# A change to a kernel

A Trainium2 kernel in raw Bass. Each change is traced through the code before it is run; then its result is given, and at the end why.

## The inputs

From the reference program:

~~~python
D_MODEL = 2048
BATCH = 1
SEQ = 256
DEPTH = 1
HEAD_DIM = 128
N_MIX_HEADS = D_MODEL // HEAD_DIM
A_HEADS = N_MIX_HEADS // 4
B_HEADS = (N_MIX_HEADS - A_HEADS) // 2
C_HEADS = N_MIX_HEADS - A_HEADS - B_HEADS
A_DK = HEAD_DIM
A_DV = HEAD_DIM
A_W = A_HEADS * A_DK
B_W = B_HEADS * HEAD_DIM
C_W = C_HEADS * HEAD_DIM
MIX_W = A_W + B_W + C_W
IN_SPLITS = [A_W, A_W, A_W, A_W, B_W, B_W, B_W, B_HEADS, C_W, C_W, C_W]
IN_COLS = sum(IN_SPLITS)
A_CHUNK = 64
B_Q_BLOCK = 128
C_BLOCK = 256
C_TOPK = 3
C_Q_BLOCK = 64
D_FF = 5632
CONV_W = 3
PLE_DIM = 256
EPS = 1e-6
TINY = 1e-30
NEG = -1e30
MIX_WIDTH = D_MODEL
BLOCK = 128
SWA_HEADS = 16
SWA_KV_HEADS = 2
SWA_HEAD_DIM = 64
SWA_GROUP = SWA_HEADS // SWA_KV_HEADS
WINDOW = 128
REL_BUCKETS = 32
REL_MAX_DIST = 128
MLA_HEADS = 8
MLA_Q_RANK = 384
MLA_KV_RANK = 128
MLA_NOPE_DIM = 128
MLA_ROPE_DIM = 64
MLA_V_DIM = 128
MLA_QK_DIM = MLA_NOPE_DIM + MLA_ROPE_DIM
ROPE_THETA = 10000.0
D_FF_2 = 4 * D_MODEL
OFF_SWA_Q = 0
def setup_inputs(seed=0):
    out = dict(first_inputs(seed))
    for name, value in second_inputs(seed + 1).items():
        if name != "x":
            out[name + "_2"] = value
    return out
def setup_inputs(seed=0):
    import zlib
    import numpy as np
    out = dict(_drawn_inputs(seed))
    spreads = {}
    factors = {'attn_norm': 3.946,
     'fox_bf': 4.395,
     'hgrn_onorm': 8.0,
     'fox_qnorm': 8.0,
     'fox_knorm': 8.0,
     'moba_qnorm': 8.0,
     'moba_knorm': 8.0,
     'ffn_norm': 4.233,
     'conv_b': 8.0,
     'ple_norm': 64.0,
     'b_mod_2': 5.096,
     'attn_norm_g_2': 8.0,
     'swa_sinks_2': 200.0,
     'rel_bias_2': 12.301,
     'mla_q_norm_g_2': 31.587,
     'mla_kv_norm_g_2': 38.469,
     'mlp_norm_g_2': 22.836,
     'final_norm_g_2': 21.845}
    for name, (base, spread) in spreads.items():
        noise = np.random.default_rng([zlib.crc32(name.encode()), seed]).standard_normal(out[name].shape)
        drawn = base * np.exp(spread * noise) if base else spread * noise
        out[name] = __import__('jax').numpy.asarray(drawn.astype(out[name].dtype))
    for name, factor in factors.items():
        out[name] = (out[name] * factor).astype(out[name].dtype)
    return out
~~~

## The kernel

This version passes the check below. Parts that the changes do not touch are left out, as marked.

~~~python
from contextlib import ExitStack
import numpy as np
import concourse.bass as bass
from concourse import mybir
F32 = mybir.dt.float32
F32R = mybir.dt.float32r
ACT = mybir.ActivationFunctionType
ALU = mybir.AluOpType
AX = mybir.AxisListType
P = 128
T = 256
DM = 2048
KB = DM // P
EPS = 1e-6
TINY = 1e-30
NEG = -1e30
HD = 128
A_H, B_H, C_H = 4, 6, 6
D_FF = 5632
D_FF2 = 8192
SWA_H, SWA_D, SWA_KV = 16, 64, 2
MLA_H, MLA_N, MLA_R = 8, 128, 64
MLA_QR, MLA_KVR = 384, 128
REL = 32
LVL = [1, 2, 4, 8, 16, 32, 64]
LN_SPLIT = 2.0 ** -40
SLOPES = [float(np.float32(2.0) ** np.float32(-8.0 * (i + 1) / C_H)) for i in range(C_H)]
CH = 8
# ... lines 29 to 31 left out
U_A, U_B, U_C = 16, 19, 18
U_OUT = 8
U_FFN1 = 3 * D_FF // P
U_PLEP, U_PLEG = 2, 16
U_IN2 = 16
U_UQ, U_UKV = 3, 2
U_FFN2 = 2 * D_FF2 // P
UNITS = U_A + U_B + U_C + 2 * U_OUT + U_FFN1 + U_PLEP + U_PLEG + U_IN2 + U_UQ + U_UKV + 2 * U_OUT + U_FFN2
RAW = 4
HS = 4
LOOK = 3
NMOD = 2 * 6 * KB
MOD_SLOTS = 2
COLS = {}
# ... lines 46 to 52 left out
def stages(*names):
    return {n: i + 1 for i, n in enumerate(names)}
class Counts:
    def __init__(self, eng, **start):
        self.eng, self.n, self.i, self.per = eng, dict(start), None, {}
    def val(self, name, value):
        step = self.per.get(name, 0)
        return value + self.i * step if step else value
    def loop(self, times, body, **per):
        before = dict(self.n)
# ... lines 63 to 66 left out
        assert all(up[k] == per.get(k, 0) for k in up), (up, per)
# ... lines 68 to 78 stand in the diff
        base = [16512]
        def at(name, shape, off_kb, dt=F32):
            return nc.alloc_sbuf_tensor_at(name, shape, dt, offset=base[0] + int(off_kb * 1024))
# ... lines 82 to 86 left out
        modraw = at("modraw", [P, MOD_SLOTS, 1024], 64)
        cb = at("cb", [P, 2048], 72)
        tbias = at("tbias", [P, SWA_H, T], 64)
        x = at("x", [P, KB, T], 80)
        xs = at("xs", [P, KB, 2, T], 96, F32R)
# ... lines 92 to 98 stand in the diff
        ones = at("ones", [P, P], 181.5)
# ... lines 100 to 102 left out
        mod = at("mod", [P, 6 * KB], 185.75)
        modt = at("modt", [P, 3 * CH], 186.125)
        modp = at("modp", [P, NMOD], 186.25)
        gmod = at("gmod", [P, 2 * KB], 187)
# ... lines 107 to 111 left out
        sq = at("sq", [P, 2, 4, T], T0)
        rstd = at("rstd", [P, T], T0 + 9)
# ... lines 114 to 120 left out
        kq = at("kq", [P, A_H, T], T0 + 4)
        atd = at("atd", [P, 2, 512], T0 + 8)
        at01 = at("at01", [P, 512], T0 + 12)
        vtok = at("vtok", [P, 2, 512], T0 + 14)
# ... lines 125 to 134 left out
        cossin = at("cossin", [P, 2, T], T0 + 17)
        perm = at("perm", [P, P], T0 + 19)
        rtmp = at("rtmp", [P, 2, T], T0 + 3)
        relb = at("relb", [REL + 1, SWA_H], T0)
        oneh = at("oneh", [REL + 1, 384], T0 + 8.5)
        rrow = at("rrow", [SWA_H, 384], T0 + 10)
# ... lines 141 to 145 left out
        cv = at("cv", [P, 2, T], 166.25)
# ... lines 147 to 153 stand in the diff
        s_modl = [sem(f"mod_loaded{i}") for i in range(MOD_SLOTS)]
        s_modu, s_mod = sem("mod_used"), sem("mod_ready")
# ... lines 156 to 158 left out
        s_crow, s_cw, s_cb = map(sem, ("c_silu_ready", "c_silu_written", "c_spread"))
        s_x = [sem(f"x_loaded{g}") for g in range(4)]
        s_w0, s_const = sem("first_half_loaded"), sem("constants_loaded")
        s_hc, s_scl, s_tap = sem("low_half_copied"), sem("block_scaled"), sem("last_tap_ready")
        s_ones = sem("ones_ready")
# ... lines 164 to 166 left out
        s_ha, s_hv, s_hp = map(sem, ("hgrn_act", "hgrn_dve", "hgrn_pe"))
# ... lines 168 to 174 left out
        s_rl, s_rp, s_rr, s_rw, s_rb = map(sem, (
            "rel_loaded", "rel_rows_psum", "rel_rows_sbuf", "rel_rows_written", "bias_loaded"))
# ... lines 177 to 181 left out
        cols = lambda name: par[:, COLS[name][0]:COLS[name][0] + COLS[name][1]]
        col = lambda name, k=0: par[:, COLS[name][0] + k:COLS[name][0] + k + 1]
# ... lines 184 to 195 left out
        J_FOX, J_MOBA, J_SWA, J_MLA = 0, B_H, B_H + C_H, B_H + C_H + SWA_H
        J_END = J_MLA + MLA_H
        N_ATTN, N_FFN, N_PLE, N_ATTN2, N_MLP2, N_FINAL = range(6)
        XS = {}
# ... lines 200 to 217 left out
        XPAIR = [xs[:, k, :, :] for k in range(KB)]
# ... lines 219 to 221 left out
        SCALED = {"B": U_A, "C": U_A + U_B, "out": U_A + U_B + U_C,
                  "pleg": U_A + U_B + U_C + 2 * (D_FF // P)}
        hpairs = lambda buf, n=CH: [hs[:, buf, j, :, :] for j in range(n)]
        GAIN_XS = {N_ATTN: "attn", N_FFN: "ffn", N_PLE: "ple", N_ATTN2: "attn2", N_MLP2: "mlp2"}
# ... lines 226 to 232 stand in the diff
        IN2_HALVES = 2 * (U_IN2 + U_UQ + U_UKV)
        MLA_J = 5
        SQ_EIGHT, SQ_QUAD, SQ_PLE = 5, 3, 10
        SUM_EIGHT, SUM_QUAD, SUM_PLE = (9, 13), (7,), (14, 22, 30)
# ... lines 237 to 242 stand in the diff
        mla_steps = lambda i: share(MLA_H + JOB_LAG, i, MLA_J, 2 * U_OUT)
        qt = lambda t: slice(t * P, (t + 1) * P)
        into = lambda j, n: strip[:, 2 * B_H - 1 - j:2 * B_H - 1 - j + n]
        spread = lambda j, n: ident[0:n, j:j + 1].to_broadcast([n, P])
        part = lambda t: slice(P * t, P * (2 * t + 1))
# ... lines 248 to 265 left out
        def swa_job(h):
# ... lines 267 to 273 stand in the diff
            r = slice(MLA_R * (h % 2), MLA_R * (h % 2) + MLA_R)
            return dict(scores=lambda t: [(sec[:, QN + h, qt(t)], sec[:, KN + h, 0:keys(t)]),
                                          (sec[r, QR + h // 2, qt(t)], sec[r, KR, 0:keys(t)])],
                        bias=causal, scale=(MLA_N + MLA_R) ** -0.5, slope=None, sink=None,
# ... lines 278 to 310 left out
        def _(pool):
            pool.dma_start(crow[:, :], a["c"]).then_inc(s_c, 16)
            pool.wait_ge(s_raw[1], 16)
            for n in range(MOD_SLOTS):
                pool.dma_start(modraw[:, n, :], a["wmod"][n, :, :]).then_inc(s_modl[n], 16)
            pool.wait_ge(s_crow, 1)
# ... lines 317 to 323 stand in the diff
                                   a["wmod"][bass.ds(i * MOD_SLOTS + (MOD_SLOTS + n), 1), :, :]
                                   .rearrange("a p n -> p a n")).then_inc(s_modl[n], 16)
            pool.wait_ge(s_xs, XS["attn2"] + 16)
# ... lines 327 to 338 stand in the diff
        def _(pe):
            c = Counts(pe, h=0, b=0, hp=0)
            def unit(kind, src, xwait=None, between=None, joined=False):
# ... lines 342 to 371 left out
            def square_sums(n, g):
                pe.wait_ge(s_sqs, 4 * n + g + 1)
                nc.tensor.matmul(PS[4][:, 0:T], ones[:, :], sqs[:, g, :], start=g == 0, stop=g == 3).then_inc(s_ssq, 1)
# ... lines 375 to 402 left out
            def job_step(j0, make, n, j):
# ... lines 404 to 422 left out
                if 0 <= j - 2 < n:
# ... lines 424 to 427 left out
# ... lines 428 to 441 stand in the diff
                        qs = (kq[:, h, qt(t if lv < 128 else 1)] if lv else sec[:, S1 + h, qt(t)])
# ... lines 443 to 452 stand in the diff
                                                    ident[:, :])
# ... lines 454 to 460 stand in the diff
                        nc.tensor.matmul(o[:, q:q + P], vtok[:, 0, hc], atd[:, 0, hc], start=True, stop=True)
# ... lines 462 to 479 stand in the diff
                if 0 <= i - FOX_V < B_H // 2:
                    pe.wait_ge(s_scl, SCALED["C"])
# ... lines 482 to 499 left out
            def eights(name, between, n):
                for u in range(U_OUT):
                    unit("eight", XPAIR[0:8], XS[name] if u == 0 else None, lambda q: between(2 * u + q))
                for u in range(U_OUT):
                    unit("eight", XPAIR[8:16], XS[name] + 8 if u == 0 else None,
                         lambda q: early_sums(n, 2 * u + q, SUM_EIGHT))
            eights("mix", moba, N_FFN)
            def down(buf):
                c.n["hp"] += CH
                pe.wait_ge(s_h, c.val("hp", c.n["hp"]))
                for _ in range(KB // 2):
                    unit("eight", hpairs(buf))
# ... lines 512 to 518 stand in the diff
# ... lines 519 to 597 left out
            ups(XPAIR, name="mlp2")
# ... lines 599 to 609 left out
        def _(act):
# ... lines 611 to 625 left out
            def step(after=None, between=None, first=None, late=None):
                for q in range(2):
                    if first and q == 0:
                        first()
                    rnd(c.n["h"] + LOOK)
                    c.n["h"] += 1
                    if after and q == 0:
                        after()
                    if late and q == 1:
                        late()
                    if between:
                        between(q)
# ... lines 638 to 646 stand in the diff
            low_half_a = lambda: half_copy(tk_a)
# ... lines 648 to 666 left out
            def root(n):
                act.wait_ge(s_ssq, 4 * n + 4)
                nc.scalar.activation(RSTD[n][:, :], PS[4][:, 0:T], ACT.Sqrt, scale=1.0 / DM, bias=col("eps")).then_inc(s_rms, 1)
# ... lines 670 to 730 left out
            def entry(i):
                if i < 2:
                    squares(N_ATTN, 2 + i)
# ... lines 734 to 783 stand in the diff
                    act.wait_ge(s_hv, HV["done"])
                    act.wait_ge(s_scl, SCALED["C"])
# ... lines 786 to 833 left out
# ... lines 834 to 842 stand in the diff
                                     bias=cvp[:, 4 * j + 3:4 * j + 4]).then_inc(s_tap, 1)
            def gelu(j):
                c.n["g"] += 1
                act.wait_ge(s_conv, c.val("g", c.n["g"]))
                nc.scalar.activation(gel[:, j, :], cv[:, j % 2, :], ACT.Gelu_apprx_tanh).then_inc(s_gel, 1)
            def h_hi(buf, j):
                c.n["y"] += 1
# ... lines 850 to 864 stand in the diff
                         late=last if j == n - 1 else None if j else late)
            def hi_p():
                act.wait_ge(s_p, 16)
                for k in range(2):
                    nc.scalar.activation(XP[k][:, 0, :], pin[:, k, :], ACT.Copy).then_inc(s_yh, 1)
# ... lines 870 to 955 left out
            def mla(i):
                if i < MLA_H // 2:
                    v_copy(7, i)
# ... lines 959 to 964 stand in the diff
                    step((lambda: h_hi(buf, j - 1)) if j else first)
# ... lines 966 to 981 left out
        def _(dve):
            c = Counts(dve, h=0, b=0, c=0, m=0, g=0, y=0, l=0, t=0)
            def link(*ins):
                for i in ins:
                    i.then_inc(s_dch, 1)
                c.n["c"] += len(ins)
                dve.wait_ge(s_dch, c.val("c", c.n["c"]))
# ... lines 989 to 993 left out
            def half(before=None, after=None):
                if before:
                    dve.wait_ge(s_used, c.val("h", c.n["h"]))
                    before()
                sub(c.n["h"] + LOOK)
                if after:
                    after()
                c.n["h"] += 1
# ... lines 1002 to 1007 left out
            def take(dst):
                nc.vector.tensor_reduce(dst, bank()[:, :].rearrange("p (a t) -> p t a", a=2), AX.X, ALU.add
# ... lines 1010 to 1016 stand in the diff
                nc.vector.tensor_tensor(dst, tmp, by[:, :], ALU.mult).then_inc(s_scl, 1)
# ... lines 1018 to 1036 left out
            def mods(n, where=None):
                dst = modp if where is None else modt
                for j in range(n):
                    m = c.n["m"]
                    v = 16 * (m // 2 + 1)
                    dve.wait_ge(s_modl[m % 2], v + c.i * (8 * c.per["m"]) if c.per else v)
                    o = m if where is None else where + j
                    nc.vector.tensor_tensor_reduce(out=modraw[:, m % 2, :], in0=modraw[:, m % 2, :],
                                                   in1=cb[:, (m % 2) * 1024:(m % 2 + 1) * 1024],
# ... lines 1046 to 1055 stand in the diff
                def second(i):
                    if into_next and i:
                        lo_x(into_next, [i - 1])
                    early_adds(n, i, SQ_EIGHT + 1, 4)
                    mods(nmod * (i % 2))
                for part in range(2):
                    if part:
                        dve.wait_ge(s_oe, jobs_done)
                    for k in range(8 * part, 8 * part + 8):
                        lo(XS[name], k, mix[:, k, :])
                    for i in range(2 * U_OUT):
                        half((lambda: add_blocks([i - 1], gate)) if i else None,
                             after=lambda: (second(i) if part else between(i)))
                    tail(lambda: add_blocks([KB - 1], gate))
                if into_next:
                    lo_x(into_next, [KB - 1])
                square_adds(n, 3)
# ... lines 1073 to 1130 left out
                            m = nc.vector.scalar_tensor_tensor(prob[:, J % 3, part(t)], s, d["scale"], b, ALU.mult, ALU.add)
                        else:
                            m = nc.vector.scalar_tensor_tensor(prob[:, J % 3, part(t)], b, d["slope"], s, ALU.mult, ALU.add)
# ... lines 1134 to 1140 left out
                        m = nc.vector.tensor_scalar(stat(J, 0), stat(J, 3), d["sink"], -1.0, ALU.max, ALU.mult)
# ... lines 1142 to 1162 left out
            def entry(i):
                if i < 3:
                    square_adds(N_ATTN, i)
                if i == 2:
                    square_adds(N_ATTN, 3)
                if i == 3:
                    dve.wait_ge(s_cact, 1)
# ... lines 1170 to 1187 stand in the diff
                if lv < 64:
# ... lines 1189 to 1191 left out
                nc.vector.tensor_tensor(left(kq[:, :, :], lv), end, left(b, lv), ALU.subtract).then_inc(s_hv, 1)
# ... lines 1193 to 1203 left out
            def right(v, m):
# ... lines 1205 to 1212 stand in the diff
                    link(nc.vector.tensor_tensor(lbs, lbs, lbe, ALU.mult))
                    link(nc.vector.tensor_tensor(lbc, lbs, lbs, ALU.subtract))
# ... lines 1215 to 1253 stand in the diff
                    decays(k)
                if r == 1 and 0 <= k < len(LEVELS):
                    lv = LEVELS[k]
                    dve.wait_ge(s_ha, HA[f"exp{lv}"])
# ... lines 1258 to 1276 stand in the diff
            def fox(i):
                head_norm(0, S0, gsc[:, 0:1], cols("fk"), i)
                if i == FOX_V:
                    nc.vector.tensor_scalar(z, z, cols("bf")[0:B_H, :], None, ALU.add).then_inc(s_fv, 1)
# ... lines 1281 to 1295 left out
            def moba(i):
# ... lines 1297 to 1303 stand in the diff
                    dve.wait_ge(s_conv, c.val("g", c.n["g"] - 1))
                take_scaled(hg[:, q, 2:T + 2], tk, rstd)
            def conv(j):
                q, g = j % 2, c.n["g"]
                w = lambda i: cvp[:, 4 * j + i:4 * j + i + 1]
                dve.wait_ge(s_tap, c.val("g", g + 1))
                link(nc.vector.scalar_tensor_tensor(cv[:, q, :], hg[:, q, 1:T + 1], w(1), cv[:, q, :], ALU.mult, ALU.add))
                nc.vector.scalar_tensor_tensor(cv[:, q, :], hg[:, q, 0:T], w(0), cv[:, q, :], ALU.mult, ALU.add).then_inc(s_conv, 1)
                c.n["g"] += 1
# ... lines 1313 to 1323 left out
            def h_lo(buf, j):
                l = c.n["l"]
                dve.wait_ge(s_hh, c.val("l", l + 1))
# ... lines 1327 to 1329 left out
            def gates(n, first=None, lo_first=None, nmod=0, m0=None, rooted=None):
# ... lines 1331 to 1341 stand in the diff
            def units(n, ev, first=None, lo_first=None, h_lo_of=None, nmod=0, m0=None, last=None):
                for j in range(n):
                    half((lambda: ev(j - 1)) if j else first,
                         after=(lambda: h_lo_of(j - 1)) if j and h_lo_of else (lo_first if j == 0 else None))
# ... lines 1346 to 1396 left out
            def ple_add(j):
# ... lines 1398 to 1406 stand in the diff
                    rms_ready(N_PLE)
# ... lines 1408 to 1415 left out
                half((lambda: (ple_in(0), ple_in(1))) if j == 2 else None, after=lambda: ple_second(j))
# ... lines 1417 to 1432 stand in the diff
                    dve.wait_ge(s_hrms, 4)
                    link(nc.vector.reciprocal(hvr[:, :, :], hvr[:, :, :]))
                if i == LAT + 3:
# ... lines 1436 to 1440 left out
# ... lines 1441 to 1449 stand in the diff
# ... lines 1450 to 1493 left out
def kernel(**inputs):
# ... lines 1495 to 1500 left out
    def tiles(m):
        k, n = m.shape
        return m.reshape(k // P, P, n // P, P).transpose(2, 1, 0, 3)
    w = np.zeros((UNITS, P, 2, 8, P), f32)
    at = [0]
    def put(t, per_half):
        b, _, k, _ = t.shape
        if per_half == 0:
            w[at[0]:at[0] + b] = t.reshape(b, P, 2, 8, P)
            at[0] += b
        else:
            t = t.reshape(b // (2 * per_half), 2, per_half, P, k, P).transpose(0, 3, 1, 2, 4, 5)
            n = t.shape[0]
            w[at[0]:at[0] + n, :, :, 0:per_half * k] = t.reshape(n, P, 2, per_half * k, P)
            at[0] += n
# ... lines 1516 to 1522 stand in the diff
# ... lines 1523 to 1557 left out
    for name, key in (("attn", "attn_norm"), ("ffn", "ffn_norm"), ("ple", "ple_norm"), ("attn2", "attn_norm_g_2"),
                      ("mlp2", "mlp_norm_g_2"), ("final", "final_norm_g_2"), ("fq", "fox_qnorm"), ("fk", "fox_knorm"),
                      ("mq", "moba_qnorm"), ("mk", "moba_knorm"), ("onorm", "hgrn_onorm"), ("lb", "lb_logits"),
                      ("qn", "mla_q_norm_g_2"), ("kvn", "mla_kv_norm_g_2"), ("bmod", "b_mod_2")):
# ... lines 1562 to 1579 left out
    oneh = (np.arange(REL + 1)[:, None] == bucket[None, :]).astype(f32)
    rel = np.concatenate([i["rel_bias_2"], np.full((1, SWA_H), NEG, f32)], axis=0)
    half = MLA_R // 2
# ... lines 1583 to 1585 left out
    cossin = np.stack([np.cos(ang), sign * np.sin(ang)], axis=1).astype(f32)
    swap = np.where(np.arange(P) % MLA_R < half, np.arange(P) + half, np.arange(P) - half)
    perm = (np.arange(P)[:, None] == swap[None, :]).astype(f32)
    arrays = {
        "w": w.reshape(UNITS, P, 2048),
        "wmod": np.ascontiguousarray(i["w_mod_2"][0].T).reshape(6 * KB, P, 2, 1024).transpose(0, 2, 1, 3).reshape(NMOD, P, 1024),
# ... lines 1592 to 1598 stand in the diff
# ... lines 1599 to 1606 left out
~~~

## The check

Each version is built for the chip and then run in the instruction-level simulator with its race detector on. The run must end, and the outputs must be finite and agree with the reference within bounds. A version can fail by a data race, a semaphore race, a deadlock, NaN or inf, wrong values, a read of memory that it has not written, or a refusal by the build. The simulator fills memory that was never written with NaN and refuses most reads of bytes that still belong to an earlier tile.

## Change 1, to the kernel above

~~~diff
--- before.py
+++ after.py
@@ -68,11 +68,19 @@
         self.i, self.per = None, {}
         for k in up:
             self.n[k] = before[k] + times * up[k]
-HA = stages("exp_nf", "lb_exp", "vtok", "ln", "sig_q", "sig_g",
-            *[f"exp{m}" for m in LVL + [128]], "at01", "sq", "rms")
-HV = stages("lb_d", "ln_in", "w_free_q", "w_free_g", "silu_g",
-            *[x for m in LVL + [128] for x in (f"dec{m}", f"kq{m}")], "rstd", "done")
-HP = stages("vT", "lvl0", *[f"lvl{m}" for m in LVL + [128]], "o", "var", "rstd")
+H_EXP, H_REC, H_KEY, H_LNIN, H_LN, H_SCAN, H_SIGQ, H_SILUQ = 10, (12, 14), 16, 18, 19, 20, 22, 24
+H_V, H_LV, H_STEP, H_GATE = 26, 26, 4, 36
+H_END = H_LV + H_STEP * (len(LVL) + 1)
+def timed(*events):
+    return stages(*[n for _, n in sorted(events, key=lambda e: e[0])])
+HA = timed((H_EXP, "exp_nf"), (H_EXP, "lb_exp"), (H_LN, "ln"), (H_SIGQ, "sig_q"), (H_V + 1, "vtok"),
+           *[(H_LV + H_STEP * n + 1, f"exp{m}") for n, m in enumerate(LVL + [128])], (H_GATE, "sig_g"),
+           (H_END, "at01"), (H_END + 1, "sq"), (H_END + 2, "rms"))
+HV = timed((H_EXP, "lb_d"), (H_LNIN, "ln_in"), (H_SCAN, "w_free_q"), (H_SILUQ, "silu_q"),
+           *[(H_LV + H_STEP * n + d, f"{w}{m}") for n, m in enumerate(LVL + [128]) for d, w in ((0, "dec"), (1, "kq"))],
+           (H_GATE + 1, "silu_g"), (H_END + 2, "rstd"), (H_END + 3, "done"))
+HP = timed((H_V, "vT"), *[(H_LV + H_STEP * n, f"lvl{m}") for n, m in enumerate([0] + LVL + [128])],
+           (H_END + 1, "o"), (H_END + 2, "var"), (H_END + 3, "rstd"))
 def build(nc, a):
     ctx = ExitStack()
     with ctx:
@@ -92,7 +100,9 @@
         mix = at("mix", [P, KB, T], 128)
         xc = at("xc", [P, KB // 2, 2, T], 128, F32R)
         rstd_a = at("rstd_a", [P, T], 143)
-        tk_a = at("tk_a", [P, 2, T], 141)
+        tk_a = at("tk_a", [P, 3, T], 140)
+        cum = at("cum", [P, A_H, T], 132)
+        gsig = at("gsig", [P, A_H, T], 128)
         sec = at("sec", [P, 37, T], 144)
         S0, S1 = 0, 19
         ident = at("ident", [P, P], 181)
@@ -147,7 +157,7 @@
         gel = at("gel", [P, CH, T], 168.25)
         cvp = at("cvp", [P, 4 * CH], 176.25)
         PS = [ctx.enter_context(nc.psum_tensor(f"ps{i}", [P, 512], F32)) for i in range(8)]
-        rel_dram = nc.dram_tensor("rel_rows", [SWA_H, P, 384], F32, kind="Internal").ap()
+        rel_dram = nc.dram_tensor("rel_rows", [SWA_H, 384], F32, kind="Internal").ap()
         c_dram = nc.dram_tensor("c_silu", [KB, P], F32, kind="Internal").ap()
         s_raw = [sem(f"raw_loaded{i}") for i in range(RAW)]
         s_round, s_split, s_used, s_evac = map(sem, ("hi_rounded", "lo_ready", "half_used", "block_taken"))
@@ -226,7 +236,6 @@
         MOD_UNIT = 3
         JOB_LAG = 3
         LEVELS = LVL + [128]
-        LV0 = 10
         FOX_V, FOX_J, MOBA_N = 8, 13, 2 * U_C - 8
         MOBA_J = 1
         REL_AT, LAT, SWA_J = 5, 16, 20
@@ -237,6 +246,8 @@
         def share(n, i, first, end):
             i, m = i - first, end - first
             return range(n * i // m, n * (i + 1) // m) if 0 <= i < m else ()
+        IN2_MODS = 21
+        POOL_MODS = (NMOD - IN2_MODS) // 2 * 2
         fox_steps = lambda i: share(B_H + JOB_LAG, i, FOX_J, MOBA_N)
         moba_steps = lambda i: share(C_H + JOB_LAG, i, MOBA_J, 2 * U_OUT)
         swa_steps = lambda i: share(SWA_H + JOB_LAG, i, SWA_J, IN2_HALVES)
@@ -267,7 +278,7 @@
             r = slice(SWA_D * (h % 2), SWA_D * (h % 2) + SWA_D)
             kv = h // (SWA_H // SWA_KV)
             return dict(scores=lambda t: [(sec[r, SWA_Q + h // 2, qt(t)], sec[r, SWA_K + kv, 0:keys(t)])],
-                        bias=tbias[:, h, :], scale=SWA_D ** -0.5, slope=None, sink=col("sink", h),
+                        bias=tbias[:, h, ::-1], scale=SWA_D ** -0.5, slope=None, sink=col("sink", h),
                         v=[vt[:, 0, q * P + kv * SWA_D:q * P + (kv + 1) * SWA_D] for q in range(2)],
                         rows=r, out=mix[r, h // 2, :])
         def mla_job(h):
@@ -317,7 +328,7 @@
             pool.dma_start(c_dram, crow[:, :]).then_inc(s_cw, 16)
             pool.wait_ge(s_cw, 16)
             pool.dma_start(cb[:, :], bass.AP(tensor=c_dram.tensor, offset=0, ap=[[0, P], [1, KB * P]])).then_inc(s_cb, 16)
-            with pool.Fori(0, NMOD // MOD_SLOTS - 1) as i:
+            with pool.Fori(0, POOL_MODS // MOD_SLOTS - 1) as i:
                 for n in range(MOD_SLOTS):
                     pool.wait_ge(s_modu, i * MOD_SLOTS + n + 1)
                     pool.dma_start(modraw[:, n:n + 1, :],
@@ -327,12 +338,16 @@
             pool.wait_ge(s_mod, 1)
             pool.dma_start(relb[:, :], a["rel"]).then_inc(s_rl, 16)
             pool.dma_start(oneh[:, :], a["oneh"]).then_inc(s_rl, 16)
+            for m in range(POOL_MODS, NMOD):
+                pool.wait_ge(s_modu, m - MOD_SLOTS + 1)
+                pool.dma_start(modraw[:, m % MOD_SLOTS, :], a["wmod"][m, :, :]).then_inc(s_modl[m % MOD_SLOTS], 16)
             pool.wait_ge(s_rr, 1)
-            pool.dma_start(rel_dram, rrow[:, :].unsqueeze(1).to_broadcast([SWA_H, P, 384])).then_inc(s_rw, 16)
+            pool.dma_start(rel_dram, rrow[:, :]).then_inc(s_rw, 16)
             pool.wait_ge(s_rw, 16)
-            for h in range(SWA_H):
-                src = bass.AP(tensor=rel_dram.tensor, offset=h * P * 384 + P - 1, ap=[[384 - 1, P], [1, T]])
-                pool.dma_start(tbias[:, h, :], src).then_inc(s_rb, 16)
+            pool.wait_ge(s_modu, NMOD)
+            for g in range(4):
+                src = bass.AP(tensor=rel_dram.tensor, offset=g * 4 * 384, ap=[[1, P], [384, 4], [1, T]])
+                pool.dma_start(tbias[:, 4 * g:4 * g + 4, :], src).then_inc(s_rb, 16)
             pool.dma_start(cossin[:, :, :], a["cossin"]).then_inc(s_cs, 16)
             pool.dma_start(perm[:, :], a["perm"]).then_inc(s_cs, 16)
         @block.tensor
@@ -428,14 +443,8 @@
                     for q in range(3):
                         m = nc.tensor.transpose(PS[6][:, qt(q)], prob[:, J % 3, qt(q)], ident[:, :])
                     m.then_inc(s_tr, 1)
-            for u in range(U_A):
-                unit("full", XPAIR, XS["attn"] if u == 0 else None)
-                if u == 1:
-                    pe.wait_ge(s_ones, 2)
-                    for g in range(4):
-                        square_sums(N_ATTN, g)
             def level(lv):
-                pe.wait_ge(s_hv, HV[f"kq{lv}"] if lv else HV["silu_g"])
+                pe.wait_ge(s_hv, HV[f"kq{lv}"] if lv else HV["silu_q"])
                 for t in range(2 if lv < 128 else 1):
                     for h in range(A_H):
                         ks = (kq if lv else kk)[:, h, qt(t)]
@@ -443,10 +452,10 @@
                         m = nc.tensor.matmul(PS[4 + t][:, h * P:(h + 1) * P], ks, qs, start=True, stop=True)
                 m.then_inc(s_hp, 1)
             def hgrn(i):
-                k, r = divmod(i - LV0, 3)
-                if i == 0:
+                k, r = divmod(i - H_LV, H_STEP)
+                if i == H_V:
                     pe.wait_ge(s_const, 48)
-                    pe.wait_ge(s_scl, SCALED["B"])
+                    pe.wait_ge(s_scl, 3 * A_H)
                     for t in range(2):
                         for h in range(A_H):
                             m = nc.tensor.transpose(PS[6 + t][:, h * P:(h + 1) * P], sec[:, S1 + 8 + h, qt(t)],
@@ -454,7 +463,7 @@
                     m.then_inc(s_hp, 1)
                 if r == 0 and 0 <= k <= len(LEVELS):
                     level(([0] + LEVELS)[k])
-                if i == LV0 + 3 * len(LEVELS) + 1:
+                if i == H_END + 1:
                     pe.wait_ge(s_ha, HA["at01"])
                     for h in range(A_H):
                         o, q, hc = PS[6 + h // 2], (h % 2) * T, slice(h * P, (h + 1) * P)
@@ -462,18 +471,24 @@
                         nc.tensor.matmul(o[:, q + P:q + T], vtok[:, 0, hc], at01[:, hc], start=True, stop=False)
                         m = nc.tensor.matmul(o[:, q + P:q + T], vtok[:, 1, hc], atd[:, 1, hc], start=False, stop=True)
                     m.then_inc(s_hp, 1)
-                if i == LV0 + 3 * len(LEVELS) + 2:
+                if i == H_END + 2:
                     pe.wait_ge(s_ha, HA["sq"])
                     for h in range(A_H):
                         m = nc.tensor.matmul(PS[4][0:A_H, 0:T], into(h, A_H), kq[:, h, :], start=h == 0, stop=h == A_H - 1)
                     m.then_inc(s_hp, 1)
-                if i == LV0 + 3 * len(LEVELS) + 3:
+                if i == H_END + 3:
                     pe.wait_ge(s_hv, HV["rstd"])
                     for h in range(A_H):
                         m = nc.tensor.matmul(PS[4 + h // 2][:, (h % 2) * T:(h % 2 + 1) * T], spread(h, A_H),
                                              kk[0:A_H, 0, :], start=True, stop=True)
                     m.then_inc(s_hp, 1)
-            for u in range(U_B):
+            for u in range(U_A):
+                unit("full", XPAIR, XS["attn"] if u == 0 else None, lambda q: hgrn(2 * u + q))
+                if u in (1, 2):
+                    pe.wait_ge(s_ones, 2)
+                    square_sums(N_ATTN, 2 * u - 2)
+                    square_sums(N_ATTN, 2 * u - 1)
+            for u in range(U_A, U_A + U_B):
                 unit("full", XPAIR, between=lambda q: hgrn(2 * u + q))
             def fox(i):
                 head_norm(0, i)
@@ -512,7 +527,7 @@
             def ups(src, n=CH, name=None, late_sums=None):
                 for j in range(n):
                     unit("full", src, XS[name] if name and j == 0 else None)
-                    if j == 0 and late_sums is not None:
+                    if j == 1 and late_sums is not None:
                         square_sums(late_sums, 2)
                         square_sums(late_sums, 3)
             ups(XFFN, name="ffn", late_sums=N_FFN)
@@ -638,9 +653,10 @@
             def half_copy(tmps):
                 n = c.n["t"]
                 act.wait_ge(s_used, c.val("h", c.n["h"]))
-                if n >= 2:
-                    act.wait_ge(s_scl, c.val("t", n - 1))
-                nc.scalar.activation(tmps[:, n % 2, :], PS[c.n["b"] % 4][:, T:2 * T], ACT.Copy).then_inc(s_hc, 1)
+                slots = tmps.shape[1]
+                if n >= slots:
+                    act.wait_ge(s_scl, c.val("t", n - slots + 1))
+                nc.scalar.activation(tmps[:, n % slots, :], PS[c.n["b"] % 4][:, T:2 * T], ACT.Copy).then_inc(s_hc, 1)
                 c.n["t"] += 1
                 c.n["b"] += 1
             low_half = lambda: half_copy(tk)
@@ -734,50 +750,52 @@
                 if i == 2:
                     act.wait_ge(s_c, 16)
                     nc.scalar.activation(cexp[:, :], crow[:, :], ACT.Exp, scale=-1.0).then_inc(s_cact, 1)
-                if i == 4:
+                if i == 6:
                     root(N_ATTN)
-            for u in range(U_A):
-                step(between=lambda q: entry(2 * u + q), first=low_half_a if u else None)
             q4, f4, g4 = (sec[:, S1 + o:S1 + o + 4, :] for o in (0, 4, 12))
             def hgrn(i):
-                k, r = divmod(i - LV0, 3)
-                if i == 0:
-                    act.wait_ge(s_scl, SCALED["B"])
+                k, r = divmod(i - H_LV, H_STEP)
+                if i == H_EXP:
+                    act.wait_ge(s_scl, A_H)
                     nc.scalar.activation(kq[:, :, :], f4, ACT.Exp, scale=-1.0).then_inc(s_ha, 1)
                     act.wait_ge(s_hv, HV["lb_d"])
                     nc.scalar.activation(small[:, 20:24], small[:, 16:20], ACT.Exp).then_inc(s_ha, 1)
-                if i == 2:
+                if i == H_LN:
+                    act.wait_ge(s_hv, HV["ln_in"])
+                    nc.scalar.activation(f4, f4, ACT.Ln)
+                    nc.scalar.activation(kq[:, :, :], kq[:, :, :], ACT.Ln, scale=1.0 / LN_SPLIT).then_inc(s_ha, 1)
+                if i == H_SIGQ:
+                    act.wait_ge(s_hv, HV["w_free_q"])
+                    act.wait_ge(s_scl, 2 * A_H)
+                    nc.scalar.activation(kq[:, :, :], q4, ACT.Sigmoid).then_inc(s_ha, 1)
+                if i == H_V + 1:
+                    act.wait_ge(s_cw, 16)
                     act.wait_ge(s_hp, HP["vT"])
                     for t in range(2):
                         m = nc.scalar.activation(vtok[:, t, :], PS[6 + t][:, :], ACT.Copy)
                     m.then_inc(s_ha, 1)
-                if i == 5:
-                    act.wait_ge(s_hv, HV["ln_in"])
-                    nc.scalar.activation(f4, f4, ACT.Ln)
-                    nc.scalar.activation(kq[:, :, :], kq[:, :, :], ACT.Ln, scale=1.0 / LN_SPLIT).then_inc(s_ha, 1)
-                if i == 7:
-                    act.wait_ge(s_hv, HV["w_free_q"])
-                    nc.scalar.activation(kq[:, :, :], q4, ACT.Sigmoid).then_inc(s_ha, 1)
-                if i == 9:
-                    act.wait_ge(s_hv, HV["w_free_g"])
-                    nc.scalar.activation(kq[:, :, :], g4, ACT.Sigmoid).then_inc(s_ha, 1)
+                if i == H_GATE:
+                    act.wait_ge(s_scl, U_A)
+                    nc.scalar.activation(gsig[:, :, :], g4, ACT.Sigmoid).then_inc(s_ha, 1)
                 if r == 1 and 0 <= k < len(LEVELS):
                     act.wait_ge(s_hv, HV[f"dec{LEVELS[k]}"])
                     nc.scalar.activation(kq[:, :, :], kq[:, :, :], ACT.Exp).then_inc(s_ha, 1)
-                if i == LV0 + 3 * len(LEVELS):
+                if i == H_END:
                     act.wait_ge(s_hp, HP["lvl128"])
                     nc.scalar.activation(at01[:, :], PS[4][:, :], ACT.Copy).then_inc(s_ha, 1)
-                if i == LV0 + 3 * len(LEVELS) + 1:
+                if i == H_END + 1:
                     act.wait_ge(s_hp, HP["o"])
                     for g in range(2):
                         m = nc.scalar.activation(kq[:, 2 * g:2 * g + 2, :].rearrange("p a t -> p (a t)"),
                                                  PS[6 + g][:, :], ACT.Square)
                     m.then_inc(s_ha, 1)
-                if i == LV0 + 3 * len(LEVELS) + 2:
+                if i == H_END + 2:
                     act.wait_ge(s_hp, HP["var"])
                     nc.scalar.activation(kk[0:A_H, 0, :], PS[4][0:A_H, 0:T], ACT.Sqrt, scale=1.0 / HD,
                                          bias=col("eps")[0:A_H, :]).then_inc(s_ha, 1)
-            for u in range(U_B):
+            for u in range(U_A):
+                step(between=lambda q: (entry(2 * u + q), hgrn(2 * u + q)), first=low_half_a if u else None)
+            for u in range(U_A, U_A + U_B):
                 step(between=lambda q: hgrn(2 * u + q), first=low_half_a)
             def fox(i):
                 if i == 0:
@@ -834,9 +852,9 @@
             eights("out", J_MOBA, J_SWA, moba, N_FFN, "ffn")
             act.dma_start(pin[:, :, :], a["p"]).then_inc(s_p, 16)
             c.n["b"] = FIRST["ffn1"][1]
-            def tap(j):
-                g = c.n["g"]
-                act.wait_ge(s_scl, c.val("t", c.n["t"]))
+            def tap(j, back=1, ahead=0):
+                g = c.n["g"] + ahead
+                act.wait_ge(s_scl, c.val("t", c.n["t"] - back + 1))
                 if g >= 2:
                     act.wait_ge(s_gel, c.val("g", g - 1))
                 nc.scalar.activation(cv[:, j % 2, :], hg[:, j % 2, 2:T + 2], ACT.Identity, scale=cvp[:, 4 * j + 2:4 * j + 3],
@@ -850,15 +868,16 @@
                 act.wait_ge(s_hy, c.val("y", c.n["y"]))
                 nc.scalar.activation(hs[:, buf, j, 0, :], yf[:, (c.n["y"] - 1) % 2, :], ACT.Copy).then_inc(s_hh, 1)
             def gates(n=CH, first=None, after=None, rooted=None):
-                def rooted_tap():
-                    root(rooted)
-                    tap(0)
                 for j in range(n):
                     if j == 0:
                         step(first=first, after=after)
+                    elif rooted is not None and j == 1:
+                        step(first=low_half)
+                    elif rooted is not None and j == 2:
+                        step(first=low_half, after=lambda: (root(rooted), tap(0, 2, 0)),
+                             late=lambda: (tap(1, 1, 1), gelu(0), gelu(1)))
                     else:
-                        step(first=low_half, after=rooted_tap if j == 1 and rooted is not None else (lambda: tap(j - 1)),
-                             late=lambda: gelu(j - 1))
+                        step(first=low_half, after=lambda: tap(j - 1), late=lambda: gelu(j - 1))
             def ups(buf, n=CH, after=None, late=None, last=None):
                 for j in range(n):
                     step(first=low_half if j or after else None, after=(lambda: h_hi(buf, j - 1)) if j else after,
@@ -959,6 +978,7 @@
                 for j in mla_steps(i):
                     job_step(J_MLA, mla_job, MLA_H, j)
             eights("out2", J_MLA, J_END, mla, N_MLP2)
+            act.wait_ge(s_mod, 2)
             norm(N_MLP2, mod[:, 3 * KB:4 * KB])
             def ups2(buf, first=None):
                 for j in range(CH):
@@ -1010,7 +1030,7 @@
                                         ).then_inc(s_evac, 1)
             def take_scaled(dst, tmps, by):
                 n = c.n["t"]
-                tmp = tmps[:, n % 2, :]
+                tmp = tmps[:, n % tmps.shape[1], :]
                 dve.wait_ge(s_hc, c.val("t", n + 1))
                 nc.vector.tensor_tensor(tmp, bank()[:, 0:T], tmp, ALU.add).then_inc(s_evac, 1)
                 dve.wait_ge(s_evac, c.val("b", c.n["b"]))
@@ -1046,10 +1066,10 @@
                                                    scale=1.0, scalar=0.0, op0=ALU.mult, op1=ALU.add,
                                                    accum_out=dst[:, o:o + 1]).then_inc(s_modu, 1)
                     c.n["m"] += 1
-            def fulls(n, ev, nmod=lambda j: 0, between=lambda i: None, late=False):
+            def fulls(n, ev, nmod=lambda j: 0, between=lambda i: None, late=0):
                 for j in range(n):
-                    half((lambda: ev(j - 1)) if j > (2 if late else 0) else None, after=lambda: between(2 * j))
-                    half((lambda: (ev(0), ev(1))) if late and j == 2 else None,
+                    half((lambda: ev(j - 1)) if j > late else None, after=lambda: between(2 * j))
+                    half((lambda: [ev(k) for k in range(late)]) if late and j == late else None,
                          after=lambda: (between(2 * j + 1), mods(nmod(j))))
                 tail(lambda: ev(n - 1))
             def eights(name, jobs_done, between, n, gate=None, nmod=0, into_next=None):
@@ -1170,18 +1190,15 @@
                     link(nc.vector.tensor_scalar(cexp[:, :], cexp[:, :], 1.0, None, ALU.add))
                     link(nc.vector.reciprocal(cexp[:, :], cexp[:, :]))
                     nc.vector.tensor_tensor(crow[:, :], crow[:, :], cexp[:, :], ALU.mult).then_inc(s_crow, 1)
-                if i == 4:
+                if i == 6:
                     rms_ready(N_ATTN)
-                if i == 2 * MOD_UNIT:
-                    dve.wait_ge(s_cb, 16)
             keep = lambda base: lambda j: take_scaled(sec[:, base + j, :], tk_a, rstd_a)
-            fulls(U_A, keep(S1), lambda j: 2 - j % 2 if j >= MOD_UNIT else 0, entry, late=True)
-            dve.wait_ge(s_const, 48)
+            A_DST = [4, 5, 6, 7, 0, 1, 2, 3, *range(8, 16)]
             q4, f4, i4, g4 = (sec[:, S1 + o:S1 + o + 4, :] for o in (0, 4, 8, 12))
             lbd, lbe, lbs, lbc, oml = (small[:, o:o + 4] for o in (16, 20, 24, 28, 32))
             def decays(k):
                 lv, prev = LEVELS[k], ([0] + LEVELS)[k]
-                b = i4 if lv == 128 else f4
+                b = cum if lv == 128 else f4
                 n = A_H * T // (2 * lv)
                 end = left(b, lv)[:, :, lv - 1:lv].to_broadcast([P, n, lv])
                 dve.wait_ge(s_hp, HP[f"lvl{prev}"])
@@ -1205,8 +1222,8 @@
                 return v.rearrange("p h (n a m) -> p (h n) a m", a=2, m=m)[:, :, 1, :]
             mixf = mix[:, 0:4, :].rearrange("p h t -> p (h t)")
             def hgrn(i):
-                k, r = divmod(i - LV0, 3)
-                if i == 0:
+                k, r = divmod(i - H_LV, H_STEP)
+                if i == H_EXP:
                     nc.vector.tensor_tensor(lbd, cols("lb"), cols("lb"), ALU.subtract).then_inc(s_hv, 1)
                     dve.wait_ge(s_ha, HA["lb_exp"])
                     link(nc.vector.reciprocal(lbs, lbe))
@@ -1215,39 +1232,37 @@
                     link(nc.vector.tensor_scalar(oml, lbc, -1.0, 1.0, ALU.mult, ALU.add))
                     link(nc.vector.tensor_scalar(kk[:, :, :], kq[:, :, :], 1.0 / TINY, None, ALU.min))
                     link(nc.vector.tensor_scalar(kq[:, :, :], kk[:, :, :], 1.0, None, ALU.add))
-                if i in (1, 2):
-                    half = kq[:, 2 * i - 2:2 * i, :]
-                    link(nc.vector.reciprocal(half, half))
-                if i == 3:
+                if i in H_REC:
+                    n = 2 * H_REC.index(i)
+                    link(nc.vector.reciprocal(kq[:, n:n + 2, :], kq[:, n:n + 2, :]))
+                if i == H_KEY:
                     link(*[nc.vector.scalar_tensor_tensor(kk[:, h, :], kk[:, h, :], oml[:, h:h + 1], kq[:, h, :],
                                                           ALU.mult, ALU.mult) for h in range(A_H)])
                     link(*[nc.vector.tensor_scalar(kq[:, h, :], kq[:, h, :], oml[:, h:h + 1], lbc[:, h:h + 1],
                                                    ALU.mult, ALU.add) for h in range(A_H)])
-                if i == 4:
+                if i == H_LNIN:
                     nc.vector.tensor_scalar(f4, kq[:, :, :], LN_SPLIT, None, ALU.max)
                     nc.vector.tensor_scalar(kq[:, :, :], kq[:, :, :], TINY, LN_SPLIT, ALU.max, ALU.min).then_inc(s_hv, 1)
-                if i == 6:
+                if i == H_SCAN:
                     dve.wait_ge(s_ha, HA["ln"])
                     nc.vector.tensor_tensor(f4, f4, kq[:, :, :], ALU.add).then_inc(s_hv, 1)
                     dve.wait_ge(s_hv, HV["w_free_q"])
-                    dve.wait_ge(s_hp, HP["vT"])
                     for h in range(A_H):
                         for t in range(2):
-                            m = nc.vector.tensor_tensor_scan(i4[:, h, qt(t)], ones[:, :], f4[:, h, qt(t)], 0.0,
+                            m = nc.vector.tensor_tensor_scan(cum[:, h, qt(t)], ones[:, :], f4[:, h, qt(t)], 0.0,
                                                              ALU.mult, ALU.add)
                     link(m)
-                if i == 7:
+                if i == H_SCAN + 1:
                     for h in range(A_H):
                         for t in range(4):
                             s = slice(64 * t, 64 * t + 64)
                             m = nc.vector.tensor_tensor_scan(f4[:, h, s], ones[:, 0:64], f4[:, h, s], 0.0,
                                                              ALU.mult, ALU.add)
                     link(m)
-                if i in (8, 9):
-                    name, v = ("q", q4) if i == 8 else ("g", g4)
-                    dve.wait_ge(s_ha, HA["sig_" + name])
-                    nc.vector.tensor_tensor(v, v, kq[:, :, :], ALU.mult).then_inc(s_hv, 1)
-                    dve.wait_ge(s_hv, HV["w_free_g" if i == 8 else "silu_g"])
+                if i == H_SILUQ:
+                    dve.wait_ge(s_ha, HA["sig_q"])
+                    nc.vector.tensor_tensor(q4, q4, kq[:, :, :], ALU.mult).then_inc(s_hv, 1)
+                    dve.wait_ge(s_hv, HV["silu_q"])
                 if r == 0 and 0 <= k < len(LEVELS):
                     if k == 0:
                         dve.wait_ge(s_hm, 16)
@@ -1258,19 +1273,26 @@
                     nc.vector.tensor_tensor(left(kq[:, :, :], lv), left(kq[:, :, :], lv), left(kk[:, :, :], lv), ALU.mult)
                     nc.vector.tensor_tensor(right(kq[:, :, :], lv), right(kq[:, :, :], lv), right(q4, lv),
                                             ALU.mult).then_inc(s_hv, 1)
-                if i == LV0 + 3 * len(LEVELS) + 2:
+                if i == H_GATE + 1:
+                    dve.wait_ge(s_ha, HA["sig_g"])
+                    nc.vector.tensor_tensor(g4, g4, gsig[:, :, :], ALU.mult).then_inc(s_hv, 1)
+                if i == H_END + 2:
+                    dve.wait_ge(s_hv, HV["silu_g"])
                     dve.wait_ge(s_ha, HA["rms"])
                     nc.vector.reciprocal(kk[0:A_H, 0, :], kk[0:A_H, 0, :]).then_inc(s_hv, 1)
                     link(*[nc.vector.scalar_tensor_tensor(mixf[:, 512 * g:512 * (g + 1)], PS[6 + g][:, :], cols("onorm"),
                                                           g4[:, 2 * g:2 * g + 2, :].rearrange("p h t -> p (h t)"),
                                                           ALU.mult, ALU.mult) for g in range(2)])
-                if i == LV0 + 3 * len(LEVELS) + 3:
+                if i == H_END + 3:
                     dve.wait_ge(s_hp, HP["rstd"])
                     for g in range(2):
                         m = nc.vector.tensor_tensor(mixf[:, 512 * g:512 * (g + 1)], mixf[:, 512 * g:512 * (g + 1)],
                                                     PS[4 + g][:, :], ALU.mult)
                     m.then_inc(s_hv, 1)
-            fulls(U_B, keep(S0), between=hgrn)
+            fulls(U_A, lambda j: keep(S1)(A_DST[j]), between=lambda i: (entry(i), hgrn(i)), late=3)
+            fulls(U_B, keep(S0), between=lambda i: hgrn(2 * U_A + i))
+            dve.wait_ge(s_const, 48)
+            dve.wait_ge(s_cb, 16)
             link(nc.vector.tensor_scalar(gsc[:, 0:1], cols("fq"), HD ** -0.5, None, ALU.mult),
                  nc.vector.tensor_scalar(gsc[:, 1:2], cols("mq"), HD ** -0.5, None, ALU.mult))
             z = sec[0:B_H, S0 + 18, :]
@@ -1297,7 +1319,7 @@
                 for j in moba_steps(i):
                     job_step(J_MOBA, moba_job, C_H, j)
             dve.wait_ge(s_oe, J_MOBA)
-            eights("mix", J_SWA, moba, N_FFN, nmod=1, into_next="ffn")
+            eights("mix", J_SWA, moba, N_FFN, into_next="ffn")
             def gate_in(j):
                 q = j % 2
                 if c.n["g"] >= 2:
@@ -1331,11 +1353,12 @@
                 def late():
                     rms_ready(rooted)
                     dve.wait_ge(s_used, c.n["h"])
-                    gate_in(0)
-                    conv(0)
+                    for j in range(2):
+                        gate_in(j)
+                        conv(j)
                 for j in range(n):
-                    if j == 1 and rooted is not None:
-                        half(after=late)
+                    if rooted is not None and j in (1, 2):
+                        half(after=late if j == 2 else None)
                     else:
                         half((lambda: gate_in(j - 1)) if j else first, after=(lambda: conv(j - 1)) if j else lo_first)
                     half(after=lambda: mods(nmod, m0 if m0 is None else m0 + j * nmod))
@@ -1398,9 +1421,10 @@
                 dve.wait_ge(s_ps, j + 1)
                 link(nc.vector.tensor_tensor(up[:, j % 2, :], yf[:, j % 2, :], mix[:, j, :], ALU.mult))
                 nc.vector.tensor_tensor(x[:, j, :], x[:, j, :], up[:, j % 2, :], ALU.add).then_inc(s_pled, 1)
-            rest = NMOD - c.n["m"]
+            rest = NMOD - IN2_MODS - c.n["m"]
+            assert rest >= 0 and NMOD - IN2_MODS >= 4 * KB
             def ple_first(j):
-                mods(rest * (j + 1) // U_PLEG - rest * j // U_PLEG)
+                mods(len(share(rest, j, 3, U_PLEG)))
                 if j == 0:
                     square_adds(N_PLE, 3)
                 if j == 2:
@@ -1417,16 +1441,19 @@
             tail(lambda: ple_in(U_PLEG - 1))
             ple_add(U_PLEG - 1)
             square_adds(N_ATTN2, 3)
-            parts = modp[:, :].rearrange("p (n a) -> p n a", a=2)
-            link(nc.vector.tensor_tensor(mod[:, :], parts[:, :, 0], parts[:, :, 1], ALU.add))
-            link(nc.vector.tensor_tensor(mod[:, :], mod[:, :], cols("bmod"), ALU.add))
+            def mod_parts(n0, n1):
+                part = modp[:, 2 * n0 * KB:2 * n1 * KB].rearrange("p (n a) -> p n a", a=2)
+                m = mod[:, n0 * KB:n1 * KB]
+                link(nc.vector.tensor_tensor(m, part[:, :, 0], part[:, :, 1], ALU.add))
+                link(nc.vector.tensor_tensor(m, m, cols("bmod")[:, n0 * KB:n1 * KB], ALU.add))
             SH1, SC1, G1, SH2, SC2, G2 = (mod[:, KB * i:KB * (i + 1)] for i in range(6))
-            link(nc.vector.tensor_scalar(gmod[:, 0:KB], SC1, 1.0, None, ALU.add),
-                 nc.vector.tensor_scalar(gmod[:, KB:2 * KB], SC2, 1.0, None, ALU.add))
-            link(nc.vector.tensor_tensor(gmod[:, 0:KB], gmod[:, 0:KB], cols("attn2"), ALU.mult))
-            m = nc.vector.tensor_tensor(gmod[:, KB:2 * KB], gmod[:, KB:2 * KB], cols("mlp2"), ALU.mult)
-            m.then_inc(s_mod, 1)
-            dve.wait_ge(s_mod, 1)
+            def gained(n, scale, weight):
+                g = gmod[:, n * KB:(n + 1) * KB]
+                link(nc.vector.tensor_scalar(g, scale, 1.0, None, ALU.add))
+                nc.vector.tensor_tensor(g, g, weight, ALU.mult).then_inc(s_mod, 1)
+                dve.wait_ge(s_mod, n + 1)
+            mod_parts(0, 2)
+            gained(0, SC1, cols("attn2"))
             norm(N_ATTN2, gmod[:, 0:KB], SH1)
             def swa(i):
                 if i == LAT + 2:
@@ -1441,9 +1468,11 @@
                     dve.wait_ge(s_qk, 2)
                 for j in swa_steps(i):
                     if j == 0:
-                        dve.wait_ge(s_rb, 16 * SWA_H)
+                        dve.wait_ge(s_rb, 64)
                     job_step(J_SWA, swa_job, SWA_H, j)
-            fulls(U_IN2, lambda j: take(sec[:, j, :]), between=swa)
+            fulls(U_IN2, lambda j: take(sec[:, j, :]), lambda j: len(share(IN2_MODS, j, 0, 7)), swa)
+            mod_parts(2, 6)
+            gained(1, SC2, cols("mlp2"))
             for k in range(4):
                 lo(XS["cq"], k, sec[:, CQ + k, :])
             for n in range(len(LATENT_DST)):
@@ -1516,7 +1545,9 @@
     w_in = i["w_in"][0]
     a_w, b_w, c_w = A_H * HD, B_H * HD, C_H * HD
     o = 4 * a_w + 3 * b_w
-    put(tiles(w_in[:, 0:o]), 0)
+    put(tiles(w_in[:, a_w:2 * a_w]), 0)
+    put(tiles(w_in[:, 0:a_w]), 0)
+    put(tiles(w_in[:, 2 * a_w:o]), 0)
     put(tiles(w_in[:, o:o + P]), 0)
     put(tiles(w_in[:, o + B_H:o + B_H + 3 * c_w]), 0)
     for k in (0, KB // 2):
@@ -1592,7 +1623,7 @@
         "x": feature_major(i["x"][0]), "p": feature_major(i["p"][0, 0]),
         "c": i["c_2"].reshape(KB, P),
         "par": par, "ident": np.eye(P, dtype=f32), "dist": dist, "causal": causal, "hmask": hmask,
-        "rel": rel, "oneh": oneh, "cossin": cossin, "perm": perm,
+        "rel": rel, "oneh": np.concatenate([oneh[:, 382::-1], oneh[:, 383:]], axis=1), "cossin": cossin, "perm": perm,
     }
     nc = bacc.Bacc("TRN2", target_bir_lowering=False, num_devices=1)
     aps = {}
~~~

### Trace

1. Hunks in order.
   - Stage tables: new H_* times; HA, HV and HP are sorted by time.
   - `tk_a` has three slots at 140; new `cum` at 132, `gsig` at 128.
   - `rel_dram` is [16,384]; LV0 removed; IN2_MODS = 21 and POOL_MODS added; `tbias` is read reversed.
   - Pool: shorter Fori, later loop over m = POOL_MODS..NMOD-1, four bias DMAs.
   - PE: hgrn moved into U_A, square sums split over u = 1, 2; `late_sums` at j = 1.
   - ACT: `half_copy` by slot count, root at i = 6, hgrn retimed, `tap`/`gates` with two blocks late, `s_mod` wait of 2.
   - DVE: `fulls` late count, A_DST, `cum`/`gsig`, moved `s_const` and `s_cb` waits, `gates` late, `rest`, split mod computation, 21 mods in IN2.
   - Host: weight order f, q, rest; reversed `oneh`.

2. Stage order. ACT at i=27 runs vtok then exp1; HA lists vtok before exp1 at key 27 and the sort is stable. H_GATE = 36 puts sig_g between exp4 (35) and exp8 (39). DVE: silu_g at 37 lies between kq4 (35) and dec8 (38). PE: i=26 issues vT then lvl0; lvl128 at 26+32 = 58; o, var, rstd at 59 to 61. U_A+U_B gives 70 halves, so 61 is reached. Every stage value matches its issue order.

3. Space. `tk_a`: 3*256*4 = 3 KiB, 140 to 143, ending where `rstd_a` begins. `cum` is 132 to 136 and `gsig` 128 to 132, both inside `mix`. Does `mixf` (128 to 132) overwrite `gsig` too early? The write at H_END+2 follows `dve.wait_ge(s_hv, HV["silu_g"])`, the completion of the only gsig read. Some other buffers' addresses are left out.

4. Start of U_A. Copies 0, 1, 2 happen at u = 1, 2, 3; copy 3 waits `s_scl` >= 3-3+1 = 1, which frees slot 0. DVE evaluates blocks 0, 1, 2 before half 7, after `rms_ready` at half 6. PE unit 4 needs bank 0, evacuated there. Root at ACT i=6 needs four sums, issued after units 1 and 2; DVE has made the partials by half 2. No cycle appears.

5. hgrn inputs. A_DST sends blocks 0..3 to f4, 4..7 to q4, and 8..11 to i4, matching the host's f, q, rest order. ACT waits `s_scl` 4 at i=10 (block 3 is taken at DVE half 8), 8 at i=22, and 16 at i=36; PE waits 12 at i=26, with block 11 taken at half 24. The DVE scan now writes `cum`, so its old vT wait for overwriting i4 is not needed.

6. The removed early `s_const` wait: DVE reads `cols("lb")` at i=10 with `s_const` now waited after U_B. Is par loaded? DVE has passed `rms_ready` at i=6, which waits for ACT's root, and that root reads `col("eps")` in the same par tensor. What orders par before ACT is in left-out lines. This stays unproven but is not a seen fault. The `s_cb` wait still precedes the next shown section after U_B, and U_A and U_B now have zero mods.

7. ffn1 gates: ACT copies blocks 0 and 1, then root and `tap(0, 2, 0)`, which waits `s_scl` for block 0. DVE runs `gate_in(0); conv(0); gate_in(1); conv(1)`. `tap(1, 1, 1)` comes at q=1 after a rounding that needs PE half 4 only. DVE has already issued its splits through half 7 before `late`. The pair closes.

8. Bias rows: reversed columns 382..0 plus column 383. tbias[p,t'] is rev[p+t'], and reading it reversed gives the original column 382-(p+255-t) = 127-p+t, as the old 383-step read gave. Values agree. A step of -1 is allowed for VectorE; the Trainium skill's perf-mode rules mention step ±1.

9. Mod chunks, Pool side. NMOD = 2*6*16 = 192. POOL_MODS = (192-21)//2*2 = 171//2*2 = 170. Pool preloads m = 0, 1, then `pool.Fori(0, POOL_MODS // MOD_SLOTS - 1)` makes 84 trips of two loads: trip 0 loads 2 and 3; trip 42 loads 86 and 87; trip 83 loads 168 and 169. The wait `i * MOD_SLOTS + n + 1` equals m-1, correct for two slots. So 170 chunks, m = 0..169, are loaded before Pool reaches `pool.wait_ge(s_xs, XS["attn2"] + 16)` and `pool.wait_ge(s_mod, 1)`. Chunk 170 is issued only by the later `for m in range(POOL_MODS, NMOD)`, after that second wait.

10. Mod chunks, DVE side. `rest = NMOD - IN2_MODS - c.n["m"]` makes the count after PLE equal 171, whatever came before. `mods(len(share(rest, j, 3, U_PLEG)))`: j=3 takes the first share, with i=0 and m=13; j=15 has i=12 and its range ends at rest*13//13 = rest. Thus the PLE phase consumes m = 0..170, one more chunk than Pool preloaded. IN2 confirms the count: share(21, j, 0, 7) gives 3 for each of j=0..6, 21 in all, so 171+21 = 192.

11. Does anything deliver m=170 early? `mods` for m=170 waits `s_modl[0]` >= 16*(170//2+1) = 1376. Slot 0 received m = 0, 2, ..., 168: 85 loads, 1360. The sole remaining producer is Pool's later loop, whose first m is 170. Pool stands before it at `pool.wait_ge(s_mod, 1)`.

12. Who raises `s_mod`? Its first increment is in `gained(0, SC1, cols("attn2"))`, called by DVE after the PLE loop, `tail(...)`, `ple_add` and `mod_parts(0, 2)`. DVE is in order and stopped inside `ple_first(15)` at the `s_modl[0]` wait. DVE waits on Pool, and Pool waits on DVE. Could another increment of `s_mod` come earlier? ACT and Pool only wait on it in the shown lines, and `gained` waits for `n + 1`, so its first call expects to be the first increment. In the old code the preload and Fori together loaded all 192 chunks before `s_mod`, so this cycle is new.

13. Would the remaining places change this? After that point Pool's `s_modu` NMOD wait and the tbias writes over modraw and cb would be ordered by `pool.wait_ge(s_modu, NMOD)`; ACT's `s_mod` 2 comes after `gained(1)`. Neither breaks the cycle, since neither supplies chunk 170.

14. Weighing. The odd count 171 against the even preload of 170 leaves DVE at 1360 of 1376 on every schedule, and depends on no timing. The left-out placement behind the moved `s_const` wait is only an unproven risk. The run should stop in the PLE phase, with DVE waiting for chunk 170 and Pool waiting for `s_mod`: a deadlock is the forecast.

Verdict before the run: it deadlocks (chance of passing: 4 in 100).

### Result

The version deadlocked.

~~~text
DeadlockException: Deadlock detected!
simulate(): machine quiescent with 17 timeline(s) still parked — deadlock:
  Core 0: DVE waits for PL, PL waits for DVE.
  The program has branches, so an instruction said to be still to come may never run.
  Core 0: DVE is stuck at I-16221 (CustomDveAnt, kernel.py:1064): mod_loaded0 (Sem108) is 1360 and must be >= 1376. PL I-
~~~

## Trying a fix

Steps 9 to 12 found this fault: 1360 is slot 0's 85 loads through chunk 168, and 1376 is what chunk 170 needs. Rounding `POOL_MODS` up supplies that chunk before `pool.wait_ge(s_mod, 1)` and keeps `IN2_MODS` at 21.

~~~diff
--- before.py
+++ after.py
@@ -248,5 +248,5 @@
             return range(n * i // m, n * (i + 1) // m) if 0 <= i < m else ()
         IN2_MODS = 21
-        POOL_MODS = (NMOD - IN2_MODS) // 2 * 2
+        POOL_MODS = (NMOD - IN2_MODS + MOD_SLOTS - 1) // MOD_SLOTS * MOD_SLOTS
         fox_steps = lambda i: share(B_H + JOB_LAG, i, FOX_J, MOBA_N)
         moba_steps = lambda i: share(C_H + JOB_LAG, i, MOBA_J, 2 * U_OUT)
~~~

`POOL_MODS` becomes 172, so 85 trips load chunks 2 to 171. Chunk 171 waits for `s_modu` >= 170, which DVE reaches within its 171 chunks before `s_mod`, so Pool gets through. The later loop starts at 172 and needs 171 uses, already made. No space changes. The remaining risk is what the stop hid: the split `mod_parts`, the reversed bias and `tbias` written over `modraw`. Their printed counts and addresses agree. Chance of passing: 82 in 100.

The patched version passed the check.

The run confirms the cause: with `POOL_MODS` at 172 the cycle is gone and the whole check passes, though the patched version was not run on a chip. The patch cures the fault; it quiets nothing. It gives up only the later fetch of chunk 171, now issued in the `Fori` loop. `IN2_MODS = 22` is another place: both counts would be 170, with one chunk moved to the IN2 phase; no run tested it.

## Why change 1 failed

The rule comes from the code: a producer must issue every load that its consumer takes before a signal, ahead of its own wait for that signal or for anything that follows it. Before the change the preload and the one `Fori` loop loaded all 192 chunks ahead of both waits, so no split could fall short. A chip would hang too (not run), since the Trainium skill's page on debugging hangs lists unsatisfiable semaphore waits as a cause.

The trace in hindsight. Steps 9, 10 and 12 decided it, and their counts hold, with two slips beside them. Step 10 says that the PLE phase consumes m = 0..170, but `rest` subtracts `c.n["m"]`, what earlier phases took; 171 is the count by the end of that phase. Step 11 says "Pool stands before it at `pool.wait_ge(s_mod, 1)`", but the wait `pool.wait_ge(s_xs, XS["attn2"] + 16)` comes first, and the blocks that it counts likely follow `norm(N_ATTN2, ...)`, after `s_mod`; so Pool likely stops there. The cycle is the same. Step 6's doubt about par and step 7's account of rounding and splits rested on left-out lines; the patched version keeps both places and passes the check.

To carry over. When a stream of loads is split around a wait on its consumer, count in chunks what the consumer takes before it signals, and check that rounding to the slot count leaves the producer no fewer loaded before that wait.
